# A change to a kernel

A Trainium2 kernel in Tile. Each change is traced through the code before it is run; then its result is given, and at the end why.

## The inputs

From the reference program:

~~~python
D_MODEL = 1024
BATCH = 1
SEQ = 256
DEPTH = 4
N_MIXERS = 3
N_GDN = (DEPTH + 2) // 3
N_SB = (DEPTH + 1) // 3
N_DSA = DEPTH // 3
D_FF = 2816
NORM_EPS = 1e-6
ROPE_THETA = 500000.0
Q_BLOCK = 128
GDN_HEADS = 8
GDN_HEAD_DIM = 128
GDN_DIM = GDN_HEADS * GDN_HEAD_DIM
GDN_CONV = 4
GDN_CHUNK = 64
GDN_IN = 4 * GDN_DIM + 2 * GDN_HEADS
SB_HEADS = 8
SB_HEAD_DIM = 128
SB_DIM = SB_HEADS * SB_HEAD_DIM
DSA_HEADS = 8
DSA_Q_RANK = 384
DSA_KV_RANK = 256
DSA_ROPE_DIM = 32
DSA_NOPE_DIM = 96
DSA_QK_DIM = DSA_ROPE_DIM + DSA_NOPE_DIM
DSA_V_DIM = 128
DSA_IDX_HEADS = 8
DSA_IDX_DIM = 64
DSA_TOPK_MAX = 256
DSA_IN = DSA_Q_RANK + DSA_KV_RANK + DSA_ROPE_DIM + DSA_IDX_DIM + DSA_IDX_HEADS
DEPTH_2 = 2
GLA_HEADS = 4
GLA_DK = 128
GLA_DV = 128
GLA_QK = GLA_HEADS * GLA_DK
GLA_V = GLA_HEADS * GLA_DV
GLA_GATE_RANK = 16
GLA_GATE_NORM = 16.0
GLA_CHUNK = 64
GMLP_GROUPS = 4
GMLP_GROUP_CH = 128
GMLP_WIDTH = GMLP_GROUPS * GMLP_GROUP_CH
GMLP_CHUNK = 128
MOBA_HEADS = 4
MOBA_HD = 128
def setup_inputs(seed=0):
    out = dict(first_inputs(seed))
    for name, value in second_inputs(seed + 1).items():
        if name != "x":
            out[name + "_2"] = value
    return out
def setup_inputs(seed=0):
    import zlib
    import numpy as np
    out = dict(_drawn_inputs(seed))
    spreads = {}
    factors = {'dsa_cq_norm': 3.186,
     'dsa_ckv_norm': 8.0,
     'dsa_kidx_norm': 3.281,
     'b_gate_2': 7.629,
     'gla_norm_w_2': 26.928,
     'gmlp_ln_g_2': 52.31,
     'gmlp_ln_b_2': 50.008,
     'gmlp_b_s_2': 2.996}
    for name, (base, spread) in spreads.items():
        noise = np.random.default_rng([zlib.crc32(name.encode()), seed]).standard_normal(out[name].shape)
        drawn = base * np.exp(spread * noise) if base else spread * noise
        out[name] = jnp.asarray(drawn.astype(out[name].dtype))
    for name, factor in factors.items():
        out[name] = (out[name] * factor).astype(out[name].dtype)
    return out
~~~

## The kernel

This version passes the check below. Parts that the changes do not touch are left out, as marked.

~~~python
from collections import deque
from contextlib import ExitStack, contextmanager
import numpy as np
import concourse.bacc as bacc
import concourse.bass as bass
import concourse.tile as tile
from concourse import mybir
from concourse.bass_utils import run_bass_kernel_spmd
from concourse.masks import make_identity
F32 = mybir.dt.float32
F32R = mybir.dt.float32r
I32 = mybir.dt.int32
# ... lines 13 to 15 left out
P = 128
S = 256
D = 1024
NK = D // P
# ... lines 20 to 26 stand in the diff
ALPHA = 4**0.25
def pack(a):
    k, n = a.shape
    return a.reshape(k // P, P, n).transpose(1, 0, 2).reshape(P, -1)
def cols(v):
    return v.reshape(-1, P).T
class Params:
    def __init__(self):
        self.parts, self.at, self.n = [], {}, 0
    def add(self, name, a):
        assert a.shape[0] == P and a.ndim == 2
        self.parts.append(a)
        self.at[name] = (self.n, a.shape[1])
        self.n += a.shape[1]
# ... lines 41 to 50 left out
def rows(v):
    return np.broadcast_to(v.reshape(1, -1), (P, v.size))
def padded(w):
    return np.concatenate([w, np.zeros((w.shape[0], P - w.shape[1]), w.dtype)], axis=1)
def gdn_blocks(w, wo):
    z = lambda c: [pack(w[:512, c : c + 512]), pack(w[512:, c : c + 512])]
# ... lines 57 to 65 stand in the diff
        for t in (2, 0, 1):
            c = t * 1024 + g * 512
            out += [pack(w[:512, c : c + 512]), pack(w[512:, c : c + 512])]
# ... lines 69 to 89 left out
    f1, f2 = i["w_ff1_2"][l], i["w_ff2_2"][l]
# ... lines 91 to 117 left out
def layout(i, stages):
    blocks = []
# ... lines 120 to 128 stand in the diff
        if st[0] == "s":
            l = int(st[1])
            blocks += second_blocks(i, l)
# ... lines 132 to 134 left out
            small[f"{st}_gup"] = np.concatenate([i["w_gate_up_2"][l], i["b_gate_2"][l][None]], axis=0)
            for n in ("gmlp_ln_g", "gmlp_ln_b", "ln1_g", "ln1_b", "ln2_g", "ln2_b"):
                small[f"{st}_{n}"] = i[n + "_2"][l].reshape(1, -1)
# ... lines 138 to 146 stand in the diff
                prm.add(f"{st}_conv", i["gdn_conv"][j].reshape(4, 24, P).transpose(2, 1, 0).reshape(P, 96))
                prm.add(f"{st}_al", rows(i["gdn_a_log"][j]))
                prm.add(f"{st}_dt", rows(i["gdn_dt_bias"][j]))
# ... lines 150 to 152 left out
            else:
                n = ["w_in", "w_uq", "w_qidx", "w_uk", "w_uv", "w_out"]
                blocks += dsa_blocks(*[i["dsa_" + z][j] for z in n])
# ... lines 156 to 162 stand in the diff
        self.t = [b.t(2, S, dt=F32R) for _ in range(n // 2)] + [b.t(S, dt=F32R).unsqueeze(1) for _ in range(n % 2)]
    def __getitem__(self, i):
# ... lines 165 to 185 stand in the diff
    def rank(self, p):
        now, self.tc.cur_priority = self.tc.cur_priority, p
        yield
        self.tc.cur_priority = now
    def behind(self, a, b):
        if b is not None:
            nosync = mybir.DependencyInfo(mybir.DependencyClass.NoSync, mybir.DependencyReason.DATA)
            self.tc.add_manual_dep(a.ins, b.ins.name, nosync, reason="order")
    def uid(self, s):
        self.n += 1
        return f"{s}_{self.n}"
# ... lines 197 to 199 left out
    def sb(self, shape, tag, dt=F32, bufs=4):
        return self.ap.tile(shape, dt, tag=tag, name=self.uid(tag), bufs=bufs)
    def bank(self, tag):
        return self.ps.tile([P, 512], F32, tag=tag, name=self.uid(tag), bufs={"acc": 4}.get(tag, 2))
    def t(self, *shape, dt=F32):
        n = int(np.prod(shape))
        i = self.slots.popleft()
        t = self.ap.tile([P, 512], dt, tag=f"s{i}", name=self.uid(f"s{i}"), bufs=1)[:, :n]
        self.owner[t.tensor.name] = i
        if len(shape) == 1:
            return t
        names = "abc"[: len(shape)]
        return t.rearrange(f"p ({' '.join(names)}) -> p {' '.join(names)}", **dict(zip(names[1:], shape[1:])))
    def ts(self, k, *shape, dt=F32):
        return [self.t(*shape, dt=dt) for _ in range(k)]
    def free(self, *tiles):
        for t in tiles:
            if isinstance(t, (list, tuple)):
                self.free(*t)
            elif isinstance(t, Blocks):
# ... lines 220 to 239 stand in the diff
            m = min(n, a - i) * b
# ... lines 241 to 255 stand in the diff
        return rows
    def w2(self):
        return self.weights(4, 512) + self.weights(4, 512)
    def mm3(self, out, xh, xl, wh, wl, start, stop):
        mm = self.nc.tensor.matmul
        mm(out, xh, wh, start=start, stop=False)
        mm(out, xh, wl, start=False, stop=False)
        mm(out, xl, wh, start=False, stop=stop)
    def rsqrt(self, v, n):
        V = self.nc.vector
        i1 = self.sb([P, n], f"rsi{n}", I32)
        i2 = self.sb([P, n], f"rsj{n}", I32)
        y = self.sb([P, n], f"rsy{n}")
        a = self.sb([P, n], f"rsa{n}")
        V.tensor_scalar(i1, v.bitcast(I32), 1, -1, ALU.logical_shift_right, ALU.bitwise_xor)
        V.tensor_scalar(i2, i1, 0x5F3759E0, None, ALU.add)
        src = i2.bitcast(F32)
        for _ in range(3):
            V.scalar_tensor_tensor(a, src, -0.5, src, ALU.mult, ALU.mult)
            V.tensor_tensor(a, a, v, ALU.mult)
            V.scalar_tensor_tensor(y, a, 1.5, src, ALU.add, ALU.mult)
            src = y
        return y
    def rsqrt1(self, v):
        V = self.nc.vector
# ... lines 281 to 289 left out
        V.tensor_scalar(q, h, 0.375, -1.25, ALU.mult, ALU.add)
# ... lines 291 to 344 stand in the diff
            self.nc.tensor.matmul(ps[:, t * P : t * P + P], self.ones, dg, start=True, stop=True)
        rb = self.t(S)
        self.nc.scalar.copy(rb, ps)
        return rb
    def accumulate(self, acc, pairs, first, last):
        ws = [self.weights(2, 1024) for _ in pairs]
        n = len(pairs)
        order = [(i, a, t, c) for i in range(n) for a in range(2) for t in range(2) for c in range(2)]
        if last:
            self.mark = None
            order = [(i, a, t, c) for t in range(2) for c in range(2) for i in range(n) for a in range(2)]
        for i, a, t, c in order:
            if last and t and self.mark is None:
                self.mark = self.tc.cur_priority
            (hT, lT), (wh, wl) = pairs[i], ws[i][a]
            q = slice(t * P, t * P + P)
# ... lines 361 to 366 stand in the diff
        XH, XL = X
        w = self.w2()
        order = [(k, t) for t in range(2) for k in range(NK)] if first else [(k, t) for k in range(NK) for t in range(2)]
        for i, (k, t) in enumerate(order):
            if i == len(order) // 2:
                self.mid = self.tc.cur_priority
            if first and i == 3:
                self.finish()
            wh, wl = w[k]
            q = slice(t * P, t * P + P)
            self.mm3(banks[t], XH[:, k, q], XL[:, k, q], wh, wl, k == 0, k == NK - 1)
# ... lines 378 to 435 stand in the diff
        w = self.w2()
        banks = [self.bank(tag) for _ in range(2)]
        mm = self.nc.tensor.matmul
        for k, (wh, wl) in enumerate(w):
# ... lines 440 to 460 left out
    def feat2(self, X, w, hp):
        b = self.bank("mm")
        for a in range(2):
            self.proj_feat(*X, w, b[:, a * S : a * S + S], hp * 2 + a)
        return b
    def gdn(self, x, st):
        nc, par = self.nc, self.par
        V, A, G_ = nc.vector, nc.scalar, nc.gpsimd
        mm = nc.tensor.matmul
        tri, low = par("tri"), par("low")
        bc = lambda ap, n: ap.unsqueeze(1).to_broadcast([P, n, ap.shape[-1]])
        last = lambda ap: ap.unsqueeze(2).to_broadcast([P, ap.shape[1], P])
# ... lines 473 to 490 stand in the diff
        A.copy(baT[0:16, :], b[0:16, :S])
        b = self.bank("tr")
# ... lines 493 to 504 left out
        A.activation(e2, e2, AF.Exp, scale=-1.0)
        A.activation(sp, e2, AF.Ln, bias=1.0)
# ... lines 507 to 515 left out
        b = self.bank("tr")
        mm(b[:, 0:16], tri, g, start=True, stop=True)
# ... lines 518 to 524 stand in the diff
            e, gm = self.ts(2, 4, P)
            V.tensor_tensor(gm, bc(low, 4), last(g[:, c, G * 4 : G * 4 + 4]), ALU.mult)
            ps = self.bank("tr")
# ... lines 528 to 549 left out
        at = lambda z, h, c: z[h // 2][:, h % 2, c * P : c * P + P]
# ... lines 551 to 648 left out
        def scan(G):
# ... lines 650 to 698 left out
                mm(hb(ps, h), qk[G, 1][:, h, :], u1[:, h, :], start=True, stop=True)
# ... lines 700 to 706 stand in the diff
            self.free(sq)
            V.tensor_tensor(so, so, rq[:, t], ALU.mult)
            V.tensor_tensor(so, so, rq[:, t], ALU.mult)
            V.tensor_scalar(so, so, 1.0 / P, EPS, ALU.mult, ALU.add)
            V.tensor_tensor(sg, self.rsqrt(so, 4), rq[:, t], ALU.mult)
            z = zs[G][t]
            ps = self.bank("tr")
# ... lines 714 to 750 stand in the diff
        f = lambda z: z.rearrange("p a b -> p (a b)")
        if scale is None:
            nc.scalar.copy(f(hT), ps)
            nc.vector.tensor_tensor(f(lT), ps, f(hT).bitcast(F32), ALU.subtract)
        else:
            nc.scalar.activation(f(hT), ps, AF.Copy, scale=scale)
            nc.vector.scalar_tensor_tensor(f(lT), ps, scale, f(hT).bitcast(F32), ALU.mult, ALU.subtract)
        return hT, lT
    def transpose_pair(self, get):
        ps = self.bank("tr")
        for a in range(2):
            for t in range(2):
                self.nc.tensor.transpose(ps[:, a * S + t * P : a * S + t * P + P], get(a, t), self.ident)
        return ps
    def stick(self, x, st):
# ... lines 766 to 773 stand in the diff
            nc.gpsimd.affine_select(v, v, [[0, 2], [1, P]], ALU.is_gt, 0.0, base=0, channel_multiplier=-1)
# ... lines 775 to 784 stand in the diff
            for scale, dst in ((P**-0.5, q), (1.0, k)):
# ... lines 786 to 789 left out
            for hp in range(2):
                po = self.bank("tr")
                for a in range(2):
# ... lines 793 to 809 left out
                    mm(o[:, P:], v[1][:, h * P : h * P + P], at[:, S:384], start=False, stop=True, skip_group_check=True)
                    self.free(e, sp, at)
# ... lines 812 to 821 stand in the diff
        h = r // 2
# ... lines 823 to 834 left out
        V, A = self.nc.vector, self.nc.scalar
        mm = self.nc.tensor.matmul
        ps = self.bank(tag)[:, 0:384]
# ... lines 838 to 842 left out
        parts = list(enumerate((slice(0, P), slice(P, 384))))
# ... lines 844 to 854 left out
        mm = nc.tensor.matmul
        ps, pt = self.bank(tag)[:, 0:384], self.t(384)
# ... lines 857 to 862 left out
    def halvesT(self, get, n, g):
        nc = self.nc
        H, L = Blocks(self, n), Blocks(self, n)
# ... lines 866 to 873 left out
    def dsa(self, x, st):
        nc, par = self.nc, self.par
# ... lines 876 to 883 stand in the diff
        pr, pk = self.ts(2, 488), self.ts(2, 256)
        for t in range(2):
# ... lines 886 to 900 stand in the diff
        for t in range(2):
            for i, z in enumerate((pr[t][:, 0:384], pk[t], pr[t][:, 416:480])):
                n = z.shape[1]
                junk = self.t(n)
# ... lines 905 to 909 left out
        rq, rkv = ([rn[:, 3 * t + i : 3 * t + i + 1] for t in range(2)] for i in range(2))
# ... lines 911 to 920 left out
        ki = self.t(4, 64).rearrange("p (t a) b -> p t a b", t=2)
# ... lines 922 to 938 left out
        ps = self.bank("tr")[:, :S]
# ... lines 940 to 980 left out
        for G in range(2):
# ... lines 982 to 997 left out
        ps = self.bank("tr")[:, :S]
# ... lines 999 to 1003 left out
        for hp in range(4):
# ... lines 1005 to 1033 left out
        pairs = []
        for hp in range(4):
            po = self.bank("tr")
            p = ready[hp] if hp < 2 else soft(hp, "mm")
            for a in range(2):
                h = slice((hp % 2 * 2 + a) * P, (hp % 2 * 2 + a + 1) * P)
                self.weigh(po[:, a * S : a * S + S], p[a], [v[t][hp // 2][:, h] for t in range(2)], "mm")
# ... lines 1041 to 1050 stand in the diff
        q = self.nc.gpsimd if self.cur else self.nc.sync
        for c in range(0, src.shape[-1], 512):
# ... lines 1053 to 1068 stand in the diff
        self.cmask = self.cp.tile([P, 384], F32, name="cmask")
# ... lines 1070 to 1074 left out
        V = nc.vector
# ... lines 1076 to 1105 left out
    def next(self, t, z):
        self.holds += [[None] * 2 + ["gpsimd"] * 2, [z] * 4][t]
    def deepnorm(self, x, acc, gname, bname):
        nc = self.nc
        V = nc.vector
        g, b = self.row(gname), self.row(bname)
        done = None
# ... lines 1113 to 1162 stand in the diff
        for t in range(2):
# ... lines 1164 to 1170 left out
        E1, E2, E3 = (self.ts(2, 2, S) for _ in range(3))
        bend = self.sb([P, 2, 8], "bend")
        dec = self.sb([P, 4, 4], "dec")
        for hp in range(2):
# ... lines 1175 to 1186 left out
        A.activation(dec.rearrange("p h c -> p (h c)"), f2(bend), AF.Exp)
        self.free(la)
# ... lines 1189 to 1201 stand in the diff
        sg = tokproj(AF.Silu)
        at = self.ts(2, 4, P)
# ... lines 1204 to 1245 left out
        pa = [self.halves(self.transpose_pair(lambda a, t: sg[t][:, (2 * j + a) * P : (2 * j + a + 1) * P]), par(f"{st}_on")) for j in range(2)]
        self.free(sg)
        (lg,), (lb,) = self.row(f"{st}_gmlp_ln_g"), self.row(f"{st}_gmlp_ln_b")
        ws = self.t(4, P)
        nc.gpsimd.dma_start(f2(ws), self.d[f"{st}_ws"])
        nc.gpsimd.affine_select(ws, ws, [[0, 4], [1, P]], ALU.is_ge, 0.0, base=0, channel_multiplier=-1)
# ... lines 1252 to 1254 left out
        for dst in (qT, kT):
            w = self.w2()
            q = self.ts(2, 512)
            for t in range(2):
                b = self.bank("mm")
# ... lines 1260 to 1267 stand in the diff
            self.free(q)
# ... lines 1269 to 1271 left out
        for hp in range(2):
# ... lines 1273 to 1289 left out
        pb = []
        for j in range(2):
# ... lines 1292 to 1300 left out
            pb.append(self.halves(y))
            self.free(y)
# ... lines 1303 to 1308 stand in the diff
            w = [(h[:, a, :], l[:, a, :], *z) for (h, l), rows in zip(pairs, [self.weights(2, 1024) for _ in pairs]) for a, z in enumerate(rows)]
# ... lines 1310 to 1325 left out
        pairs = [self.halves(f2(z)) for z in sums]
        self.free(sums)
        acc = self.accs()
# ... lines 1329 to 1335 stand in the diff
            A.activation(rl, b, AF.Relu)
# ... lines 1337 to 1341 left out
        hh = [square(b) for b in b2]
        for ch in range(8):
            nxt = None
# ... lines 1345 to 1350 left out
            if ch == 0:
                with self.rank(self.mid):
                    prev = [self.halves(self.transpose_pair(lambda a, t: hh[t][:, (2 * j + a) * P : (2 * j + a + 1) * P])) for j in range(2)]
                self.free(hh)
            if ch == 7:
                self.free(*X)
# ... lines 1357 to 1376 stand in the diff
                x = self.ffn(x, st)
            elif st in ("m0", "m3"):
                x = self.gdn(x, st)
            elif st == "m1":
# ... lines 1381 to 1409 stand in the diff
    r = run_bass_kernel_spmd(nc, [arrays], core_ids=[0])
    return r.results[0]["out"].reshape(1, S, D)
~~~

## The check

Each version is built for the chip and then run in the instruction-level simulator with its race detector on. The run must end, and the outputs must be finite and agree with the reference within bounds. A version can fail by a data race, a semaphore race, a deadlock, NaN or inf, wrong values, a read of memory that it has not written, or a refusal by the build. The simulator fills memory that was never written with NaN and refuses most reads of bytes that still belong to an earlier tile. Tile gives a tile its slot at its first write; tiles of one tag take their slots in the order in which the code first writes them, while other ready work may be reordered; a deadlock over slots is found when the kernel is built.

## Change 1, to the kernel above

~~~diff
--- before.py
+++ after.py
@@ -20,7 +20,7 @@
 DFF = 2816
 NCH = DFF // 256
 EPS = 1e-6
-SLOTS = 53
+SLOTS = 57
 ST = 3
 WB = 6
 LN_EPS = 1e-5
@@ -57,9 +57,7 @@
     out = z(3072) + [pack(padded(w[:, 4096:]))]
     for c in (1024, 1536, 2048, 0, 2560, 512, 3584):
         out += z(c)
-    for g in range(2):
-        out += [pack(wo[g * 512 : g * 512 + 512, c * 512 : c * 512 + 512]) for c in range(2)]
-    return out
+    return out + [pack(wo[k * 256 : k * 256 + 256]) for k in range(4)]
 def sb_blocks(w, wo):
     out = []
     for g in range(2):
@@ -120,9 +118,9 @@
     inv = np.float32(1.0) / np.float32(500000.0) ** (np.arange(16, dtype=np.float32) * np.float32(2.0 / 32))
     small = {"inv": inv.astype(np.float32).reshape(1, 16)}
     small |= {"pos": np.ascontiguousarray(i["positions_2"].reshape(2, P).T)}
+    prm, gains = Params(), Params()
     if "final" in stages:
-        small["final_g"] = i["final_norm"].reshape(1, D)
-    prm = Params()
+        gains.add("final", cols(i["final_norm"]))
     constants(prm)
     for st in stages:
         l = int(st[1]) if st[0] in "acm" else 0
@@ -138,9 +136,9 @@
         elif st[0] in "ac":
             n = "ffn1" if st[0] == "a" else "ffn2"
             blocks += ffn_blocks(i[n + "_w_gu"][l], i[n + "_w_down"][l])
-            small[f"{st}_g"] = i[n + "_norm"][l].reshape(1, D)
+            gains.add(st, cols(i[n + "_norm"][l]))
         elif st[0] == "m":
-            small[f"{st}_g"] = i["mix_norm"][l].reshape(1, D)
+            gains.add(st, cols(i["mix_norm"][l]))
             j = l // 3
             if l % 3 == 0:
                 blocks += gdn_blocks(i["gdn_w_in"][j], i["gdn_w_out"][j])
@@ -156,7 +154,7 @@
                 prm.add(f"{st}_cq", cols(i["dsa_cq_norm"][j]))
                 prm.add(f"{st}_ckv", cols(i["dsa_ckv_norm"][j]))
                 prm.add(f"{st}_ki", rows(i["dsa_kidx_norm"][j]))
-    return blocks, prm, small
+    return blocks, prm, gains, small
 class Blocks:
     def __init__(self, b, n):
         self.n = n
@@ -165,21 +163,24 @@
         p, k, s = i
         return self.t[k // 2][p, k % 2, s]
 class Build:
-    def __init__(self, nc, tc, ctx, dram, shapes, prm):
+    def __init__(self, nc, tc, ctx, dram, shapes, prm, gains):
         self.nc, self.tc, self.d = nc, tc, dram
         self.widths, self.cur, self.off = shapes, 0, 0
-        self.prm_at = prm.at
+        self.prm_at, self.gains_at = prm.at, gains.at
         pool = lambda name, **k: ctx.enter_context(tc.tile_pool(name=name, bufs=1, **k))
         self.cp = pool("const")
         self.wp = pool("wst")
         self.ap = pool("act")
         self.ps = pool("ps", space=PSUM)
-        self.n, self.mark, self.split, self.holds, self.aholds = 0, None, None, deque(), deque()
+        self.n, self.mark, self.holds = 0, None, deque()
         self.slots, self.owner = deque(range(SLOTS)), {}
         self.ident = self.cp.tile([P, P], F32, name="ident")
         make_identity(nc, self.ident)
         self.prm = self.cp.tile([P, prm.n], F32, name="prm")
-        self.later = [(6, lambda: nc.sync.dma_start(self.prm, dram["prm"]))]
+        self.gains = self.cp.tile([P, max(gains.n, 1)], F32, name="gains")
+        self.ones = self.cp.tile([P, P], F32, name="ones")
+        nc.vector.memset(self.ones, 1.0)
+        self.fetched, self.later = deque(), None
     def exp_ln(self):
         self.tc.keep_in_program_order(self.nc.scalar.preload_act_table_set("natural_log_exp_and_others"))
     @contextmanager
@@ -220,20 +221,26 @@
                 self.free(*t.t)
             else:
                 self.slots.append(self.owner.pop(t.tensor.name))
+    def fetch(self, n=1, x=lambda i: None):
+        i = self.cur + len(self.fetched)
+        w = self.widths[i]
+        st = self.wp.tile([P, 2048], F32, tag="st", name=self.uid("st"), bufs=ST)
+        src = self.d["w"][self.off : self.off + P * w].rearrange("(p w) -> p w", p=P)
+        for z in range(n):
+            q = slice(z * w // n, (z + 1) * w // n)
+            self.nc.sync.dma_start(st[:, q], src[:, q])
+            x(z)
+        self.off += P * w
+        self.fetched.append((st, w))
     def weights(self, a, b):
         nc = self.nc
-        w = self.widths[self.cur]
+        if not self.fetched:
+            self.fetch()
+        st, w = self.fetched.popleft()
         assert w == a * b, (w, a, b, self.cur)
         self.cur += 1
-        st = self.wp.tile([P, 2048], F32, tag="st", name=self.uid("st"), bufs=ST)
-        src = self.d["w"][self.off : self.off + P * w].rearrange("(p w) -> p w", p=P)
-        n = 2 if self.cur <= 2 else 1
-        for z in range(0, w, w // n):
-            last = nc.sync.dma_start(st[:, z : z + w // n], src[:, z : z + w // n])
-        for k, load in self.later:
-            if k == self.cur:
-                self.behind(load(), last)
-        self.off += P * w
+        if self.later and self.cur == 6:
+            self.later()
         rows = []
         n = 1024 // b
         for i in range(0, a, n):
@@ -241,15 +248,11 @@
             q = slice(i * b, i * b + m)
             h = self.wp.tile([P, 1024], F32R, tag="wh", name=self.uid("wh"), bufs=WB)
             l = self.wp.tile([P, 1024], F32R, tag="wl", name=self.uid("wl"), bufs=WB)
-            hold = self.aholds.popleft() if self.aholds else None
             for o in range(0, m, 512):
-                z = nc.scalar.copy(h[:, o : min(m, o + 512)], st[:, i * b + o : i * b + min(m, o + 512)])
-                self.behind(z, hold)
+                nc.scalar.copy(h[:, o : min(m, o + 512)], st[:, i * b + o : i * b + min(m, o + 512)])
             hold = self.holds.popleft() if self.holds else None
             e = nc.gpsimd if hold == "gpsimd" else nc.vector
             z = e.tensor_tensor(l[:, :m], st[:, q], h[:, :m].bitcast(F32), ALU.subtract)
-            if self.cur == 1:
-                self.split = z
             if hold and hold != "gpsimd":
                 self.behind(z, hold)
             rows += [(h[:, z : z + b], l[:, z : z + b]) for z in range(0, m, b)]
@@ -291,54 +294,52 @@
         V.tensor_scalar(q, q, h, 1.875, ALU.mult, ALU.add)
         V.tensor_scalar(z, y, q, None, ALU.mult)
         return z
-    def rms_r(self, x, t):
+    def split(self, x, g):
+        H, L = Blocks(self, NK), Blocks(self, NK)
+        o = self.gains_at[g][0]
+        for k in range(NK):
+            z, h, gk = x[k // 2][:, k % 2, :], H[:, k, :], self.gains[:, o + k : o + k + 1]
+            self.nc.scalar.activation(h, z, AF.Copy, scale=gk)
+            self.nc.vector.scalar_tensor_tensor(L[:, k, :], z, gk, h.bitcast(F32), ALU.mult, ALU.subtract)
+        return H, L
+    def norm(self, x, tag="tr"):
         nc = self.nc
-        ss = self.sb([P, 2], "ss")
-        for c in range(2):
-            junk = self.t(512)
-            nc.scalar.activation(junk, x[:, t, c * 512 : c * 512 + 512], AF.Square, accum_out=ss[:, c : c + 1])
-            self.free(junk)
-        v = self.sb([P, 1], "msq")
-        z = nc.vector.tensor_scalar(v, ss[:, 0:1], ss[:, 1:2], 1.0 / D, ALU.add, ALU.mult)
-        self.behind(z, self.split)
-        nc.vector.tensor_scalar(v, v, EPS, None, ALU.add)
-        return self.rsqrt1(v)
-    def xT(self, x, g):
+        with self.rank(self.mid):
+            sq = self.ts(4, 2, S)
+            for j in range(4):
+                nc.scalar.activation(sq[j], x[j], AF.Square)
+                if j in (1, 2):
+                    nc.gpsimd.tensor_tensor(sq[j], sq[j], sq[j - 1], ALU.add)
+            ps = self.bank(tag)
+            for t in range(2):
+                for i in range(4):
+                    nc.tensor.matmul(ps[:, t : t + 1], sq[2 + i // 2][:, i % 2, t * P : t * P + P], self.ones[:, 0:1], start=t == 0 and i == 0, stop=i == 3, skip_group_check=True)
+            self.free(sq)
+            v = self.sb([P, 2], "msq")
+            nc.vector.tensor_scalar(v, ps[:, 0:2], 1.0 / D, EPS, ALU.mult, ALU.add)
+            y = self.rsqrt(v, 2)
+            r = [y[:, t : t + 1] for t in range(2)]
+            return r, self.along(r, tag)
+    def xT(self, x):
         nc = self.nc
         H, L = Blocks(self, NK), Blocks(self, NK)
-        g = g and self.row(g)
         def part(t):
             for c in range(2):
-                src = x[:, t, c * 512 : c * 512 + 512]
-                if g:
-                    xg = self.t(512)
-                    nc.vector.tensor_tensor(xg, src, g[c], ALU.mult)
-                    src = xg
                 ps = self.bank("tr")
                 for j in range(4):
-                    nc.tensor.transpose(ps[:, j * P : j * P + P], src[:, j * P : j * P + P], self.ident)
+                    nc.tensor.transpose(ps[:, j * P : j * P + P], x[t][c][:, j * P : j * P + P], self.ident)
                 at = lambda z, j: z.t[c * 2 + j][:, :, t * P : t * P + P]
                 p = ps.rearrange("p (a b) -> p a b", a=4)
                 for j in range(2):
-                    za = nc.scalar.copy(at(H, j), p[:, 2 * j : 2 * j + 2, :])
+                    nc.scalar.copy(at(H, j), p[:, 2 * j : 2 * j + 2, :])
                 for j in range(2):
-                    zv = nc.vector.tensor_tensor(at(L, j), p[:, 2 * j : 2 * j + 2, :], at(H, j).bitcast(F32), ALU.subtract)
-                if g:
-                    self.free(xg)
-            return za, zv
-        def finish():
-            part(1)
-            if g:
-                self.free(g)
+                    nc.vector.tensor_tensor(at(L, j), p[:, 2 * j : 2 * j + 2, :], at(H, j).bitcast(F32), ALU.subtract)
+        self.finish = lambda: part(1)
         with self.rank(self.mark or self.tc.cur_priority):
-            za, zv = part(0)
-        if not self.cur:
-            self.aholds += [None] * 1 + [za] * 5
-            self.holds += [None] * 1 + [zv] * 5
-        self.finish = finish
+            part(0)
         return H, L
-    def along(self, r):
-        ps = self.bank("tr")[:, :S]
+    def along(self, r, tag="tr"):
+        ps = self.bank(tag)[:, :S]
         for t in range(2):
             dg = self.sb([P, P], "dg", bufs=2)
             self.nc.vector.tensor_scalar(dg, self.ident, r[t], None, ALU.mult)
@@ -361,6 +362,23 @@
             s = slice(c * 512, c * 512 + 512)
             self.mm3(acc[t][c], hT[:, a, q], lT[:, a, q], wh[:, s], wl[:, s], first and i == 0 and a == 0, last and i == n - 1 and a == 1)
         self.free(*pairs)
+    def accumulateT(self, acc, pairs, first, last):
+        ws = [self.weights(2, 1024) for _ in pairs]
+        mm = self.nc.tensor.matmul
+        rows = [(i, a) for i in range(len(pairs)) for a in range(2)]
+        order = [(*r, j) for r in rows for j in range(4)]
+        if last:
+            order = [(*r, j) for j in range(4) for r in rows]
+        for i, a, j in order:
+            (h, l), (wh, wl) = (z[:, a, :] for z in pairs[i]), ws[i][a]
+            begin, end = first and (i, a) == rows[0], last and (i, a) == rows[-1]
+            for f in range(2):
+                out = acc[j][:, f * S : f * S + S]
+                s = slice((2 * j + f) * P, (2 * j + f + 1) * P)
+                mm(out, wh[:, s], h, start=begin and f == 0, stop=False, skip_group_check=True)
+                mm(out, wh[:, s], l, start=False, stop=False, skip_group_check=True)
+                mm(out, wl[:, s], h, start=False, stop=end, skip_group_check=True)
+        self.free(*pairs)
     def accs(self):
         return [[self.bank("acc") for c in range(2)] for t in range(2)]
     def cols512(self, X, banks, first=False):
@@ -378,58 +396,41 @@
     def ffn(self, x, st):
         nc = self.nc
         V, A = nc.vector, nc.scalar
-        X = self.xT(x, f"{st}_g")
-        acc = self.accs()
+        X = self.split(x, st)
         f = lambda z: z.rearrange("p a b -> p (a b)")
-        gu = [self.bank("mm") for _ in range(2)]
-        r = [None, None]
-        self.cols512(X, gu, True)
-        r[0] = self.rms_r(x, 0)
-        r[1] = self.rms_r(x, 1)
-        hh = self.t(2, S)
-        for t in range(2):
-            sg = self.t(256)
-            A.activation(sg, gu[t][:, :256], AF.Silu, scale=r[t])
-            V.tensor_tensor(hh[:, t, :], gu[t][:, 256:], sg, ALU.mult)
-            self.free(sg)
-        r2, rb = self.sb([P, 2], "r2"), []
-        for t in range(2):
-            V.tensor_scalar(r2[:, t : t + 1], r[t], 0.5, None, ALU.mult)
-        def up():
-            banks = self.feat4(X)
-            if not rb:
-                with self.rank(self.mid):
-                    rb.append(self.along(r))
+        f3 = lambda z: z.rearrange("p (a s) -> p a s", a=2)
+        prev = rb = None
+        for ch in range(NCH):
+            g, u = (f3(b) for b in self.feat4(X, "tr" if ch == 1 else "mm"))
+            if ch == 0:
+                _, rb = self.norm(x, "acc")
+                acc = [self.bank("acc") for _ in range(4)]
+                rbs = rb.unsqueeze(1).to_broadcast([P, 2, S])
             sg, h = self.ts(2, 2, S)
-            g, u = (b.rearrange("p (a s) -> p a s", a=2) for b in banks)
-            V.tensor_tensor(sg, g, rb[0].unsqueeze(1).to_broadcast([P, 2, S]), ALU.mult)
+            V.tensor_tensor(sg, g, rbs, ALU.mult)
             A.activation(sg, sg, AF.Silu)
             V.tensor_tensor(h, u, sg, ALU.mult)
-            pair = self.halves(f(h))
+            nxt = self.halves(f(h))
             self.free(sg, h)
-            return pair
-        for ch in range(NCH):
-            nxt = up() if ch < NCH - 1 else None
-            if ch == 0:
-                with self.rank(self.mid):
-                    prev = self.halves(self.transpose_pair(lambda a, t: hh[:, t, a * P : a * P + P]))
-                    self.free(hh)
-            if ch < NCH - 2:
-                self.accumulate(acc, [prev], ch == 0, False)
-            elif nxt:
-                self.free(*X, rb)
-                self.accumulate(acc, [prev, nxt], False, True)
+            if ch == NCH - 1:
+                self.free(*X)
+                self.accumulateT(acc, [prev, nxt], False, True)
+            elif prev:
+                self.accumulateT(acc, [prev], ch == 1, False)
             prev = nxt
-        for t in range(2):
-            for c in range(2):
-                s = slice(c * 512, c * 512 + 512)
-                V.scalar_tensor_tensor(x[:, t, s], acc[t][c], r2[:, t : t + 1], x[:, t, s], ALU.mult, ALU.add)
+        for j in range(4):
+            y = self.t(2, S)
+            V.scalar_tensor_tensor(y, f3(acc[j]), 0.5, rbs, ALU.mult, ALU.mult)
+            V.tensor_tensor(x[j], x[j], y, ALU.add)
+            self.free(y)
+        self.free(rb)
         return x
-    def residual(self, x, acc):
-        for t in range(2):
-            for c in range(2):
-                s = slice(c * 512, c * 512 + 512)
-                self.nc.vector.tensor_tensor(x[:, t, s], acc[t][c], x[:, t, s], ALU.add)
+    def residual(self, x, pairs):
+        acc = [self.bank("acc") for _ in range(4)]
+        for j in range(2):
+            self.accumulateT(acc, pairs[2 * j : 2 * j + 2], j == 0, j == 1)
+        for j in range(4):
+            self.nc.vector.tensor_tensor(x[j], acc[j].rearrange("p (a s) -> p a s", a=2), x[j], ALU.add)
         return x
     def feat4(self, X, tag="mm"):
         XH, XL = X
@@ -473,18 +474,19 @@
         hv = lambda z: z.rearrange("p (h n) -> p h n", h=4)
         hb = lambda z, h: z[:, h * P : h * P + P]
         units = [(G, c) for G in range(2) for c in range(2)]
-        X = self.xT(x, f"{st}_g")
-        r = [self.rms_r(x, 0), None]
-        def zproj(first=False):
+        X = self.split(x, st)
+        def zproj():
             banks = [self.bank("mm") for _ in range(2)]
+            self.cols512(X, banks)
+            return banks
+        def silu(banks):
             zs = self.ts(2, 512)
-            self.cols512(X, banks, first)
-            if first:
-                r[1] = self.rms_r(x, 1)
             for t in range(2):
                 A.activation(zs[t], banks[t], AF.Silu, scale=r[t])
             return zs
-        zs = [zproj(True), None]
+        banks = zproj()
+        r, rb = self.norm(x)
+        zs = [silu(banks), None]
         b = self.bank("mm")
         self.proj_feat(*X, self.weights(8, P), b[:, :S], 0)
         baT = self.t(S)
@@ -518,7 +520,6 @@
         mm(b[:, 16:32], low, g, start=True, stop=True)
         eg = self.sb([P, 2, 2, 8], "eg")
         A.activation(eg.rearrange("p k t n -> p (k t n)"), b[:, :32], AF.Exp)
-        rb = self.along(r)
         cw = par(f"{st}_conv")
         E = {}
         for G, c in units:
@@ -700,7 +701,7 @@
             V.tensor_tensor(o1, hv(ps), tmp, ALU.add)
             self.free(u0, u1, state, qk[G, 0], qk[G, 1], tmp, q)
             return (o0, o1), rq
-        def gate(G, t, o, rq):
+        def gate(G, t, o, rq, pairs):
             so, sg, sq = self.sb([P, 4], "so"), self.sb([P, 4], "sg"), self.t(4, P)
             A.activation(sq, o[t], AF.Square)
             V.tensor_reduce(so, sq, mybir.AxisListType.X, ALU.add)
@@ -714,37 +715,26 @@
             for h in range(4):
                 V.scalar_tensor_tensor(hb(z, h), o[t][:, h, :], sg[:, h : h + 1], hb(z, h), ALU.mult, ALU.mult)
                 nc.tensor.transpose(hb(ps, h), hb(z, h), self.ident)
-            hT, lT = self.t(4, P, dt=F32R), self.t(4, P, dt=F32R)
             on = par(f"{st}_on")
-            w = lambda z: z.rearrange("p a b -> p (a b)")
-            A.activation(w(hT), ps, AF.Copy, scale=on)
-            V.scalar_tensor_tensor(w(lT), ps, on, w(hT).bitcast(F32), ALU.mult, ALU.subtract)
+            for j, (hT, lT) in enumerate(pairs):
+                p, h, l = hv(ps)[:, 2 * j : 2 * j + 2, :], *(z[:, :, t * P : t * P + P] for z in (hT, lT))
+                A.activation(h, p, AF.Copy, scale=on)
+                V.scalar_tensor_tensor(l, p, on, h.bitcast(F32), ALU.mult, ALU.subtract)
             self.free(z, o[t])
-            return hT, lT
-        def out(pairs):
-            ws = [self.weights(4, 512) for _ in range(2)]
-            for t, (hT, lT) in enumerate(pairs):
-                if t:
-                    self.mark = self.tc.cur_priority
-                for c, w in enumerate(ws):
-                    b = self.bank("mm")
-                    for h in range(4):
-                        self.mm3(b, hT[:, h, :], lT[:, h, :], *w[h], h == 0, h == 3)
-                    s = slice(c * 512, c * 512 + 512)
-                    V.tensor_tensor(x[:, t, s], b, x[:, t, s], ALU.add)
-                self.free(hT, lT)
+        def gates(G, o, rq):
+            pairs = [self.ts(2, 2, S, dt=F32R) for _ in range(2)]
+            for t in range(2):
+                gate(G, t, o, rq, pairs)
+            return pairs
         for G in range(2):
             solve(G)
         a = scan(0)
-        pa = [gate(0, t, *a) for t in range(2)]
+        pairs = gates(0, *a)
         b = scan(1)
         self.free(rb)
-        zs[1] = zproj()
+        zs[1] = silu(zproj())
         self.free(*X)
-        pb = [gate(1, t, *b) for t in range(2)]
-        out(pa)
-        out(pb)
-        return x
+        return self.residual(x, pairs + gates(1, *b))
     def halves(self, ps, scale=None):
         nc = self.nc
         hT, lT = self.ts(2, 2, S, dt=F32R)
@@ -766,8 +756,7 @@
         nc, par = self.nc, self.par
         V, A = nc.vector, nc.scalar
         mm = nc.tensor.matmul
-        X = self.xT(x, f"{st}_g")
-        r = [self.rms_r(x, 0), None]
+        X = self.split(x, st)
         pairs = []
         def strict(z):
             v = z[:, 0:384].rearrange("p (a b) -> p a b", a=3)[:, 0:3:2, :]
@@ -775,10 +764,9 @@
         for G in range(2):
             banks = [self.bank("mm") for _ in range(2)]
             q, k, v = self.ts(2, 2, S), self.ts(2, 2, S), self.ts(2, 512)
-            self.cols512(X, banks, G == 0)
+            self.cols512(X, banks)
             if G == 0:
-                r[1] = self.rms_r(x, 1)
-                rb = self.along(r)
+                r, rb = self.norm(x)
                 self.exp_ln()
             for t in range(2):
                 A.activation(v[t], banks[t], AF.Copy, scale=r[t])
@@ -812,10 +800,7 @@
                 pairs.append(self.halves(po))
             self.free(q, k, v)
         self.free(X, rb)
-        acc = self.accs()
-        for j in range(2):
-            self.accumulate(acc, pairs[2 * j : 2 * j + 2], j == 0, j == 1)
-        return self.residual(x, acc)
+        return self.residual(x, pairs)
     def rope(self, out, z, o, i, r, cos, sin):
         V = self.nc.vector
         g = z.shape[1]
@@ -876,8 +861,7 @@
         V, A = nc.vector, nc.scalar
         mm = nc.tensor.matmul
         f2 = lambda z: z.rearrange("p a b -> p (a b)")
-        X = self.xT(x, f"{st}_g")
-        r = self.rms_r(x, 0)
+        X = self.split(x, st)
         cs = lambda n, t: par(n).rearrange("p (t h) -> p t h", t=2)[:, t, :]
         w1 = self.weights(4, 488) + self.weights(4, 488)
         w2 = self.weights(8, 256)
@@ -886,15 +870,15 @@
             b = self.bank("mm")
             self.proj_tok(*X, w1, b[:, :488], t)
             if t == 0:
-                self.finish()
-            A.activation(pr[t], b[:, :488], AF.Copy, scale=r)
+                self.mid = self.tc.cur_priority
+                r, rb = self.norm(x)
+                self.free(rb)
+            A.activation(pr[t], b[:, :488], AF.Copy, scale=r[t])
             if t:
                 CH, CL = self.halvesT(lambda t, j: pr[t][:, j * P : j * P + P], 3, par(f"{st}_cq"))
             b = self.bank("mm")
             self.proj_tok(*X, w2, b[:, :256], t)
-            A.activation(pk[t], b[:, :256], AF.Copy, scale=r)
-            if t == 0:
-                r = self.rms_r(x, 1)
+            A.activation(pk[t], b[:, :256], AF.Copy, scale=r[t])
         self.free(*X)
         KH, KL = self.halvesT(lambda t, j: pk[t][:, j * P : j * P + P], 2, par(f"{st}_ckv"))
         ms = self.sb([P, 2, 3], "dms")
@@ -1041,10 +1025,7 @@
             pairs.append(self.halves(po))
             self.free(qT[hp], kT[hp])
         self.free(v, mask)
-        acc = self.accs()
-        for j in range(2):
-            self.accumulate(acc, pairs[2 * j : 2 * j + 2], j == 0, j == 1)
-        return self.residual(x, acc)
+        return self.residual(x, pairs)
     def row(self, name):
         src = self.d[name]
         out = []
@@ -1053,16 +1034,21 @@
             out.append(self.t(512))
             q.dma_start(out[-1], src[:, c : c + 512].to_broadcast([P, 512]))
         return out
-    def final(self, x):
-        g = self.row("final_g")
-        for t in range(2):
-            r = self.rms_r(x, t)
+    def final(self, x, rb):
+        nc = self.nc
+        o = self.gains_at["final"][0]
+        for k in range(NK):
+            z = x[k // 2][:, k % 2, :]
+            nc.vector.scalar_tensor_tensor(z, z, self.gains[:, o + k : o + k + 1], rb, ALU.mult, ALU.mult)
+        out = [self.ts(2, 512) for _ in range(2)]
+        for t in range(2):
             for c in range(2):
-                s = slice(c * 512, c * 512 + 512)
-                done = self.nc.vector.scalar_tensor_tensor(x[:, t, s], x[:, t, s], r, g[c], ALU.mult, ALU.mult)
-            self.next(t, done)
-        self.free(g)
-        return x
+                ps = self.bank("tr")
+                for j in range(4):
+                    nc.tensor.transpose(ps[:, j * P : j * P + P], x[c * 2 + j // 2][:, j % 2, t * P : t * P + P], self.ident)
+                nc.scalar.copy(out[t][c], ps)
+        self.free(x)
+        return out
     def turns(self):
         nc = self.nc
         self.cosp, self.sinp = self.angles()
@@ -1113,50 +1099,66 @@
         for t in range(2):
             st = self.sb([P, 2, 6], "lnst")
             for c in range(2):
-                s = slice(c * 512, c * 512 + 512)
-                z = V.scalar_tensor_tensor(x[:, t, s], x[:, t, s], ALPHA, acc[t][c], ALU.mult, ALU.add)
+                z = V.scalar_tensor_tensor(x[t][c], x[t][c], ALPHA, acc[t][c], ALU.mult, ALU.add)
                 self.behind(z, None if gname == self.end else done)
-                V.bn_stats(st[:, c, :], x[:, t, s])
+                V.bn_stats(st[:, c, :], x[t][c])
             mv = self.sb([P, 2], "lnmv")
             V.bn_aggr(mv, st)
             V.tensor_scalar(mv[:, 1:2], mv[:, 1:2], LN_EPS, None, ALU.add)
             rs = self.rsqrt1(mv[:, 1:2])
             for c in range(2):
-                z = x[:, t, c * 512 : c * 512 + 512]
+                z = x[t][c]
                 V.scalar_tensor_tensor(z, z, mv[:, 0:1], g[c], ALU.subtract, ALU.mult)
                 done = V.scalar_tensor_tensor(z, z, rs, b[c], ALU.mult, ALU.add)
             self.next(t, done)
         self.free(g, b)
         return x
-    def second(self, x, st):
+    def second(self, x, st, start):
         nc, par = self.nc, self.par
         V, A = nc.vector, nc.scalar
         mm = nc.tensor.matmul
         f2 = lambda z: z.rearrange("p a b -> p (a b)")
-        X = self.xT(x, None)
+        X = self.split(x, "final") if start else self.xT(x)
+        r, rb = (1.0, 1.0), None
         def tokproj(func, dst=None):
             w = self.w2()
             dst = dst or self.ts(2, 512)
             for t in range(2):
                 b = self.bank("mm")
                 self.proj_tok(*X, w, b, t)
-                A.activation(dst[t], b, func)
+                A.activation(dst[t], b, func, scale=r[t])
             return dst
+        def scaled(z, b):
+            if rb is None:
+                return b
+            V.tensor_tensor(f2(z), b, rb.unsqueeze(1).to_broadcast([P, 2, S]), ALU.mult)
+            return f2(z)
         def featproj(func, tag="mm"):
             dst = self.ts(2, 2, S)
             for z, b in zip(dst, self.feat4(X, tag)):
-                A.activation(f2(z), b, func)
+                A.activation(f2(z), scaled(z, b), func)
             return dst
         v = self.ts(2, 512)
         banks = [self.bank("mm") for _ in range(2)]
-        self.cols512(X, banks, True)
-        for t in range(2):
-            A.copy(v[t], banks[t])
+        self.cols512(X, banks, not start)
+        cos, sin = self.cosp, self.sinp
+        if start:
+            r, rb = self.norm(x)
+            x = self.final(x, rb)
+            cos, sin = (self.sb([P, 2, 16], n, bufs=1) for n in ("cosr", "sinr"))
+            for t in range(2):
+                V.tensor_scalar(cos[:, t], self.cosp[:, t], r[t], None, ALU.mult)
+                V.tensor_scalar(sin[:, t], self.sinp[:, t], r[t], None, ALU.mult)
+        for t in range(2):
+            A.activation(v[t], banks[t], AF.Copy, scale=r[t])
         b = self.bank("mm")
         self.proj_feat(*X, self.weights(8, P), b[:, :S], 0)
         lrT, gup = self.t(S), self.t(512)
         V.memset(lrT[0:17, :], 1.0)
-        A.copy(lrT[0:16, :], b[0:16, :S])
+        if start:
+            V.tensor_tensor(lrT[0:16, :], b[0:16, :S], rb[0:16], ALU.mult)
+        else:
+            A.copy(lrT[0:16, :], b[0:16, :S])
         nc.gpsimd.dma_start(gup[0:17, :], self.d[f"{st}_gup"])
         la, e = self.ts(2, 512), self.ts(2, 512)
         self.exp_ln()
@@ -1189,13 +1191,13 @@
         qd, ki, kd = self.ts(2, 2, S), self.ts(2, 2, S), self.ts(2, 4, P)
         w = self.w2()
         for hp in range(2):
-            b = self.feat2(X, w, hp)
+            b = scaled(qd[hp], self.feat2(X, w, hp))
             V.scalar_tensor_tensor(f2(qd[hp]), b, P**-0.5, f2(E1[hp]), ALU.mult, ALU.mult)
         w = self.w2()
         for hp in range(2):
-            b = self.feat2(X, w, hp)
+            b = scaled(ki[hp], self.feat2(X, w, hp))
+            V.tensor_tensor(f2(E3[hp]), b, f2(E3[hp]), ALU.mult)
             V.tensor_tensor(f2(ki[hp]), b, f2(E2[hp]), ALU.mult)
-            V.tensor_tensor(f2(E3[hp]), b, f2(E3[hp]), ALU.mult)
             ps = self.transpose_pair(lambda a, t: E3[hp][:, a, t * P : t * P + P])
             A.copy(f2(kd[hp]), ps)
         self.free(E1, E2, E3)
@@ -1260,8 +1262,8 @@
                 self.proj_tok(*X, w, b, t)
                 z = b.rearrange("p (h n) -> p h n", h=4)
                 o = q[t].rearrange("p (h n) -> p h n", h=4)
-                A.copy(o[:, :, 32:], z[:, :, 32:])
-                self.rope(o, z, 0, 0, 32, self.cosp[:, t, :], self.sinp[:, t, :])
+                A.activation(o[:, :, 32:], z[:, :, 32:], AF.Copy, scale=r[t])
+                self.rope(o, z, 0, 0, 32, cos[:, t, :], sin[:, t, :])
             for j in range(2):
                 ps = self.transpose_pair(lambda a, t: q[t][:, (2 * j + a) * P : (2 * j + a + 1) * P])
                 A.copy(f2(dst[j]), ps)
@@ -1303,6 +1305,8 @@
         self.free(v, lg, lb, ws, bs, u)
         gates = [featproj(AF.Sigmoid, "acc") + featproj(AF.Sigmoid) for _ in range(3)]
         self.free(*X)
+        if start:
+            self.free(rb)
         sums = gates[0]
         tags = ["acc"] * 4 + ["mm"] * 2
         for gt, pairs in zip(gates, (pa, pb, pc)):
@@ -1329,7 +1333,7 @@
         for j in range(2):
             self.accumulate(acc, pairs[2 * j : 2 * j + 2], j == 0, j == 1)
         x = self.deepnorm(x, acc, f"{st}_ln1_g", f"{st}_ln1_b")
-        X = self.xT(x, None)
+        X = self.xT(x)
         acc = self.accs()
         def square(b):
             rl, o = self.ts(2, 512)
@@ -1357,20 +1361,24 @@
             self.accumulate(acc, prev, ch == 0, ch == 7)
             prev = nxt
         return self.deepnorm(x, acc, f"{st}_ln2_g", f"{st}_ln2_b")
+    def load(self, stages):
+        nc = self.nc
+        nc.scalar.dma_start(self.gains, self.d["gains"])
+        x = self.ts(4, 2, S)
+        part = lambda j: nc.sync.dma_start(x[j].rearrange("p a s -> p (a s)"), self.d["x"][:, j * 512 : j * 512 + 512])
+        part(0)
+        self.fetch(2, lambda i: part(1 + i))
+        self.fetch(2, lambda i: i or part(3))
+        self.later = lambda: nc.sync.dma_start(self.prm, self.d["prm"])
+        return x
+    def store(self, x, stages):
+        for t in range(2):
+            for c, q in enumerate((self.nc.sync, self.nc.scalar)):
+                q.dma_start(self.d["out"][t * P : t * P + P, c * 512 : c * 512 + 512], x[t][c])
     def run(self, stages):
-        nc = self.nc
-        self.ones = self.cp.tile([P, P], F32, name="ones")
-        nc.vector.memset(self.ones, 1.0)
-        x = self.sb([P, 2, D], "x", bufs=1)
-        load = lambda t: nc.sync.dma_start(x[:, t, :], self.d["x"][t * P : t * P + P, :])
-        load(0)
-        self.later.append((2, lambda: load(1)))
-        if stages[0][0] not in "ac":
-            for _, z in self.later:
-                z()
-            self.later = []
+        x = self.load(stages)
         self.end = f"{stages[-1]}_ln2_g"
-        for st in stages:
+        for i, st in enumerate(stages):
             if "s0" in stages and st == ("c3" if "c3" in stages else stages[0]):
                 self.turns()
             if st[0] in "ac":
@@ -1381,29 +1389,25 @@
                 x = self.stick(x, st)
             elif st == "m2":
                 x = self.dsa(x, st)
-            elif st == "final":
-                x = self.final(x)
-            else:
-                x = self.second(x, st)
+            elif st != "final":
+                x = self.second(x, st, stages[i - 1] == "final")
         assert self.cur == len(self.widths)
-        for t in range(2):
-            for c, q in enumerate((nc.sync, nc.scalar)):
-                s = slice(c * 512, c * 512 + 512)
-                q.dma_start(self.d["out"][t * P : t * P + P, s], x[:, t, s])
+        self.store(x, stages)
 def build(inputs, stages=STAGES):
     inp = {k: np.asarray(v) for k, v in inputs.items()}
-    blocks, prm, small = layout(inp, stages)
+    blocks, prm, gains, small = layout(inp, stages)
     arrays = {
-        "x": np.ascontiguousarray(inp["x"].reshape(S, D)),
+        "x": pack(inp["x"].reshape(S, D).T),
         "w": np.concatenate([b.reshape(-1) for b in blocks]),
         **small,
         "prm": np.ascontiguousarray(np.concatenate(prm.parts, axis=1)),
+        "gains": np.ascontiguousarray(np.concatenate(gains.parts, axis=1)),
     }
     nc = bacc.Bacc("TRN2", target_bir_lowering=False, num_devices=1)
     d = {k: nc.dram_tensor(k, a.shape, mybir.dt.from_np(a.dtype), kind="ExternalInput").ap() for k, a in arrays.items()}
     d["out"] = nc.dram_tensor("out", (S, D), F32, kind="ExternalOutput").ap()
     with tile.TileContext(nc) as tc, ExitStack() as ctx:
-        Build(nc, tc, ctx, d, [b.shape[1] for b in blocks], prm).run(stages)
+        Build(nc, tc, ctx, d, [b.shape[1] for b in blocks], prm, gains).run(stages)
     return nc, arrays
 def kernel(**inputs):
     nc, arrays = build(inputs)
~~~

### Trace

1. Hunks in order.
- SLOTS goes 53 to 57; GDN's wo becomes four [P,2048] blocks; gains move from `small` to a `gains` parameter tile.
- Build: const tile `gains`, `ones` moved to init, `fetched` queue; `fetch` split out of `weights` (tag st).
- `split` and a new `norm` (tags s*, msq, rsy2, bank tr or acc); `xT` loses its gain; `along` gains a tag.
- `accumulateT` (four acc banks, feature-major); ffn, residual, gdn, stick and dsa use it or `norm`.
- `final` transposes back to token tiles; deepnorm and store index `x[t][c]`.
- `second` gets `start`, with `scaled`, cosr and sinr, and a swap of the E3 and ki products.
- `load`: x arrives as `pack(x.T)`.

2. Input layout. `pack` of a [1024,256] array gives column k*256+s for feature k*128+p. `part(j)` loads columns j*512 to j*512+511 into `x[j]`, so `x[j][:, f, :]` is feature block 2j+f. The first fetch's lambda gives parts 1 and 2; the second's `i or part(3)` gives part 3 at i=0 only. All four tiles are written.

3. Fetch indices. Two prefetches run with cur=0, taking widths[0] and widths[1] while `off` moves on. `weights` pops block 0, then block 1; when the queue is empty, `i = self.cur + 0`. At the third call cur=2, so widths[2]. The assertion holds throughout. `later` fires once, at cur==6. Does anything read `prm` earlier? Stage a0 takes `split` from `gains`, loaded in `load`, and calls no `par`, so an ffn first stage is safe.

4. Norm arithmetic. sq1 gains sq0, sq2 gains sq1, and sq3 stays alone, so sq2+sq3 hold all four pairs. The matmuls use i=0..3: sq[2] halves 0 and 1, sq[3] halves 0 and 1. Each contracts 128 features against ones and lands in column t on token partitions. Only t=0,i=0 has `start`. Is column 1 stale? The first matmul clears the bits of the bank, and column 1's first write finds its bit clear and overwrites, which is the rule of the Trainium skill's PSUM page. The GpSimd adds touch only SBUF.

5. `self.mid` must exist. gdn, stick and second call `cols512` first, and its printed line sets mid; dsa sets it directly. In ffn, `feat4` runs before `norm`; the rest of `feat4` is left out, so whether it sets mid on the first stage is not visible.

6. ffn order. ch=0: up 0, no accumulate. ch=1: up 1, accumulate chunk 0 with first=True. ch=9: up 9, accumulate chunk 8. ch=10: up 10, accumulate 9 and 10 with last=True. The old block order was up0, up1, down0, ..., up10, down9, down10: the same. Scaling: silu(g*r)*u, then acc*0.5*r; u's missing r is restored after the down projection.

7. ffn banks. ch=0 holds both mm banks until rb exists. norm uses acc twice, then four acc tiles follow; the third and fourth of those need the norm tiles released, and norm depends only on x. Does ch=1 need the held mm banks? It takes tr. No cycle appears.

8. `accumulateT`. Bank j holds features 2j and 2j+1 in columns 0-255 and 256-511. `start=begin and f == 0` clears the whole bank before the f=1 group begins; f=1's first write overwrites on clear bits and later ones add. No second start hits a bank within the group. In the last order j is outermost, yet each begin still comes first in its bank. Output [128,256] fp32 is 1 KiB and fits.

9. GDN output. Pair (G,j) carries heads G*4+2j+a; wo block k=2G+j holds rows k*256 on. `hv(ps)[:, 2j:2j+2]` has shape [P,2,128], equal to `hT[:, :, t*P:...]`. Both t trips fill the tile before residual reads it. The argument `gates(1, *b)` is evaluated before residual's weights.

10. dsa and stick. dsa frees rb at once and keeps r, both columns of one rsy2 tile. Four buffers serve that tag; some rsqrt calls in gdn, dsa and second are left out, so their widths are not seen, while the visible ones besides norm's use 4 or go to rsqrt1. stick frees rb after its group loop.

11. second with start. `split` gives g*x without r. v, tokproj and the copied rope part scale by r[t]; the rotated part uses cos*r and sin*r; lrT multiplies by `rb[0:16]`; featproj, qd and ki use `scaled`. Is ki's `b` overwritten early? b aliases ki, and the E3 product now comes first, so E3 reads the unscaled-by-E2 value. rb is freed after the last featproj and after X.

12. `scaled` passes `f2(z)` and b as [P,512] beside a [P,2,256] broadcast view. Both count 512 elements per partition in the same order, so as access patterns they agree. Whether the builder insists on equal ranks is not stated anywhere; this is a residual risk of a refusal.

13. `final`. x is scaled in place after split and norm have read it, reads that Tile orders. The transpose source `x[c*2+j//2][:, j%2]` is feature block 4c+j, column j of half c: correct. v's mm banks wait on norm, which uses tr; no cycle.

14. Space. The old x was 8 KiB, four slots of 2 KiB; SLOTS rises by exactly four. Gains add 416 bytes and cosr and sinr 256, so growth is small. Slot peaks rise by rb in second, a stage whose whole count is not printed.

15. Weighing: the riskiest new access is the f=1 accumulation on a bank started only by f=0, closed by the bank-wide clear and `begin and f == 0`. Open points are mid in `feat4` and the mixed ranks, both build-time and neither shown to fail. The forecast is a pass.

Verdict before the run: it passes the check (chance of passing: 70 in 100).

### Result

The version passed the check.

## Why change 1 passed

A near version read memory that it had not written, or went out of bounds:

~~~text
RuntimeError: Attempt to read data for sbuf tensor s1_2_78 (id: 11) accessed memory that's uninitialized
~~~

From that version to this one (the hunks that bear on the fault; 4 others are left out):

~~~diff
--- before.py
+++ after.py
@@ -181,5 +181,5 @@
         self.ones = self.cp.tile([P, P], F32, name="ones")
         nc.vector.memset(self.ones, 1.0)
-        self.loads = deque()
+        self.fetched, self.later = deque(), None
     def exp_ln(self):
         self.tc.keep_in_program_order(self.nc.scalar.preload_act_table_set("natural_log_exp_and_others"))
@@ -222,17 +222,24 @@
             else:
                 self.slots.append(self.owner.pop(t.tensor.name))
+    def fetch(self, n=1, x=lambda i: None):
+        i = self.cur + len(self.fetched)
+        w = self.widths[i]
+        st = self.wp.tile([P, 2048], F32, tag="st", name=self.uid("st"), bufs=ST)
+        src = self.d["w"][self.off : self.off + P * w].rearrange("(p w) -> p w", p=P)
+        for z in range(n):
+            q = slice(z * w // n, (z + 1) * w // n)
+            self.nc.sync.dma_start(st[:, q], src[:, q])
+            x(z)
+        self.off += P * w
+        self.fetched.append((st, w))
     def weights(self, a, b):
         nc = self.nc
-        w = self.widths[self.cur]
+        if not self.fetched:
+            self.fetch()
+        st, w = self.fetched.popleft()
         assert w == a * b, (w, a, b, self.cur)
         self.cur += 1
-        st = self.wp.tile([P, 2048], F32, tag="st", name=self.uid("st"), bufs=ST)
-        src = self.d["w"][self.off : self.off + P * w].rearrange("(p w) -> p w", p=P)
-        n = 2 if self.cur <= 2 else 1
-        for z in range(0, w, w // n):
-            nc.sync.dma_start(st[:, z : z + w // n], src[:, z : z + w // n])
-            if self.loads:
-                self.loads.popleft()()
-        self.off += P * w
+        if self.later and self.cur == 6:
+            self.later()
         rows = []
         n = 1024 // b
@@ -391,12 +398,12 @@
         V, A = nc.vector, nc.scalar
         X = self.split(x, st)
-        acc = [self.bank("acc") for _ in range(4)]
         f = lambda z: z.rearrange("p a b -> p (a b)")
         f3 = lambda z: z.rearrange("p (a s) -> p a s", a=2)
         prev = rb = None
         for ch in range(NCH):
-            g, u = (f3(b) for b in self.feat4(X))
+            g, u = (f3(b) for b in self.feat4(X, "tr" if ch == 1 else "mm"))
             if ch == 0:
-                _, rb = self.norm(x)
+                _, rb = self.norm(x, "acc")
+                acc = [self.bank("acc") for _ in range(4)]
                 rbs = rb.unsqueeze(1).to_broadcast([P, 2, S])
             sg, h = self.ts(2, 2, S)
@@ -1359,9 +1366,9 @@
         nc.scalar.dma_start(self.gains, self.d["gains"])
         x = self.ts(4, 2, S)
-        load = lambda z, src: lambda: nc.sync.dma_start(z, src)
-        self.loads += [load(x[j].rearrange("p a s -> p (a s)"), self.d["x"][:, j * 512 : j * 512 + 512]) for j in range(4)]
-        self.loads.popleft()()
-        self.loads += [lambda: None] * 4
-        self.loads.append(load(self.prm, self.d["prm"]))
+        part = lambda j: nc.sync.dma_start(x[j].rearrange("p a s -> p (a s)"), self.d["x"][:, j * 512 : j * 512 + 512])
+        part(0)
+        self.fetch(2, lambda i: part(1 + i))
+        self.fetch(2, lambda i: i or part(3))
+        self.later = lambda: nc.sync.dma_start(self.prm, self.d["prm"])
         return x
     def store(self, x, stages):
~~~

The place most easily broken is the feature-major input: `x` is now four tiles, and the first stage's `split` reads `x[k // 2]` for all of them, so every part must be issued before that read is traced.

In this version `load` does it itself: `part(0)`, then `self.fetch(2, lambda i: part(1 + i))` issues parts 1 and 2, and `self.fetch(2, lambda i: i or part(3))` issues part 3. Only afterwards does a stage run. `fetched` then hands the two prefetched blocks to `weights` in order.

The near version queued the four loads in `self.loads`, issued one by `self.loads.popleft()()`, and left the rest to be popped inside `weights`, after each weight DMA. But `ffn` calls `X = self.split(x, st)` before `feat4` reaches any weights. So the reads of tiles 1 to 3 came ahead of their writes in code order, and Tile can only order a read after a write already traced. The message names `s1_2_78`: `uid` numbers names in order and `slots` starts at 0, so `s1_2` is the second tile that `load` takes, `x[1]`, the first whose load was still queued. The deciding rule, that the ScalarE and VectorE reads in `split` may not touch never-written memory, comes from the checker and the message; the order comes from the code.

On a chip. No chip run of this version is shown, and a pass in the simulator leaves that open.

The trace in hindsight. The forecast was right. Step 2 decided it: the two fetch lambdas issue parts 1, 2 and 3, so "All four tiles are written"; that they come before the first `split` follows from `x = self.load(stages)` standing ahead of the stage loop, which step 2 leaves unsaid. Step 3 closes the matching case for `prm` and `gains`.

Recounted: block order up9, down8, up10, down9, down10 holds, and the slot growth of four 2 KiB tiles equals the old 8 KiB `x`.

Step 5 rested on the left-out part of `feat4`, step 10 on left-out `rsqrt` calls, step 14 on an unprinted slot count. The pass settles these for the build, and the mixed ranks of step 12 too.

To carry over. When a load is split into parts and issued through callbacks, run the callbacks by hand and check that each tile's write is traced before the first stage's read of that tile, not merely somewhere in the program.
